# A change to a kernel

A Trainium2 kernel in Tile for eight cores. Each change is traced through the code before it is run; then its result is given, and at the end why.

## The inputs

From the reference program:

~~~python
D_MODEL = 1024
BATCH = 1
SEQ = 512
DEPTH = 1
MLA_HEADS = 8
MLA_Q_LORA = 256
MLA_KV_LORA = 256
MLA_NOPE = 64
MLA_ROPE = 32
MLA_V = 64
ROPE_THETA = 10000.0
DIL_PAIRS = ((128, 1), (512, 4), (2048, 16))
DIL_GROUPS = 3
DIL_HEADS_PER_GROUP = 4
DIL_HEAD_DIM = 128
DIL_HEADS = DIL_GROUPS * DIL_HEADS_PER_GROUP
MEM_LEN = 256
MEM_HEADS = 4
MEM_HEAD_DIM = 128
D_FF = 2816
N_BRANCHES = 3
Q_BLOCK = 128
EPS = 1e-5
ALPHA = (2 * DEPTH) ** 0.25
BETA = (8 * DEPTH) ** -0.25
MLA_OUT = MLA_HEADS * MLA_V
DIL_OUT = DIL_HEADS_PER_GROUP * DIL_HEAD_DIM
DIL_QKV = 3 * DIL_HEADS * DIL_HEAD_DIM
MEM_OUT = MEM_HEADS * MEM_HEAD_DIM
GATE_COLS = N_BRANCHES * D_MODEL
IN_SPLITS = (MLA_Q_LORA, MLA_KV_LORA, MLA_ROPE, DIL_QKV, MEM_OUT, GATE_COLS)
IN_COLS = MLA_Q_LORA + MLA_KV_LORA + MLA_ROPE + DIL_QKV + MEM_OUT + GATE_COLS
kernel_name = "hybrid_gated_mla_dilated_mem_encoder"
_first_inputs = setup_float32
_narrow_inputs = setup_float32
~~~

The reference program's inputs, by name, type and shape, before any split over the cores:

~~~text
x: bfloat16 [1, 512, 1024]
mem: bfloat16 [1, 256, 1024]
w_in: bfloat16 [1, 1024, 8736]
mla_q_norm: bfloat16 [1, 256]
mla_kv_norm: bfloat16 [1, 256]
w_uq: bfloat16 [1, 256, 768]
w_ukv: bfloat16 [1, 256, 1024]
w_mem_kv: bfloat16 [1, 1024, 1024]
w_br_mla: bfloat16 [1, 512, 1024]
w_br_dil: bfloat16 [1, 512, 1024]
w_br_mem: bfloat16 [1, 512, 1024]
w_o: bfloat16 [1, 1024, 1024]
ffn1_w_gate: bfloat16 [1, 1024, 2816]
ffn1_w_up: bfloat16 [1, 1024, 2816]
ffn1_w_down: bfloat16 [1, 2816, 1024]
ffn2_w_gate: bfloat16 [1, 1024, 2816]
ffn2_w_up: bfloat16 [1, 1024, 2816]
ffn2_w_down: bfloat16 [1, 2816, 1024]
ln1_g: bfloat16 [1, 1024]
ln1_b: bfloat16 [1, 1024]
ln2_g: bfloat16 [1, 1024]
ln2_b: bfloat16 [1, 1024]
ln3_g: bfloat16 [1, 1024]
ln3_b: bfloat16 [1, 1024]
~~~

## The kernel

This version passes the check below. Parts that the changes do not touch are left out, as marked.

~~~python
import contextlib
import numpy as np
import ml_dtypes
import concourse.bass as bass
from concourse.replica_groups import get_hbm_peer
from concourse import mybir
BF = mybir.dt.bfloat16
F32, FR = mybir.dt.float32, mybir.dt.float32r
I32 = mybir.dt.int32
AF = mybir.ActivationFunctionType
OP = mybir.AluOpType
AX = mybir.AxisListType
GROUPS = [list(range(8))]
ALPHA = 2.0 ** 0.25
EPS = 1e-5
CORE = ("core_a", "core_b", "hbm")
def input_shard_spec():
    return {
        "ffn1_w_gate": (None, None, CORE),
        "ffn1_w_up": (None, None, CORE),
        "ffn1_w_down": (None, CORE, None),
        "ffn2_w_gate": (None, None, CORE),
        "ffn2_w_up": (None, None, CORE),
        "ffn2_w_down": (None, CORE, None),
        "w_uq": (None, None, CORE),
        "w_ukv": (None, None, CORE),
    }
def _rope():
    pos = np.arange(512, dtype=np.float32)
    inv = (1.0 / (10000.0 ** (np.arange(0, 32, 2, dtype=np.float32) / 32))).astype(np.float32)
    ang = pos[:, None] * inv[None, :]
    cos, sin = np.cos(ang).T, np.sin(ang).T
    return np.concatenate([cos, cos, -sin, sin], 0).astype(np.float32)
def _tables():
# ... lines 35 to 56 left out
    for c in range(8):
        slopes[c, :, 0:3] = -sl[:, c // 2][None]
        slopes[c, 64 * (c % 2):64 * (c % 2) + 64, 3] = 0.5
    return tq, kown, lmat, dist.astype(ml_dtypes.bfloat16), slopes
def kernel(tc, ins, outs):
    nc = tc.nc
    V, S, G, PE, SP = nc.vector, nc.scalar, nc.gpsimd, nc.tensor, nc.sync
# ... lines 64 to 71 left out
    SYNC = mybir.DependencyInfo(mybir.DependencyClass.Sync, mybir.DependencyReason.DATA)
    with contextlib.ExitStack() as es:
        W = es.enter_context(tc.sbuf_pool(name="wts", bufs=1))
        A = es.enter_context(tc.sbuf_pool(name="acts", bufs=1))
        T = es.enter_context(tc.sbuf_pool(name="tmp", bufs=2))
        P = es.enter_context(tc.psum_pool(name="ps", bufs=1))
        es.enter_context(tc.manual_schedule())
        def mmp(shape=(128, 512), dt=F32, name="mm"):
            return P.tile(list(shape), dt, name=name, tag="mm", bufs=4)
        def accp(shape=(128, 512), dt=F32, name="acc"):
            return P.tile(list(shape), dt, name=name, tag="acc", bufs=2)
        def tpp(shape=(128, 1024), dt=BF, name="tp"):
            return P.tile(list(shape), dt, name=name, tag="tp", bufs=1)
        def stp(shape=(128, 512), dt=F32, name="st"):
            return P.tile(list(shape), dt, name=name, tag="st", bufs=1)
        def mm(o, lhsT, rhs, start, stop, **k):
            return PE.matmul(o, lhsT=lhsT, rhs=rhs, start=start, stop=stop, **k)
        def evac(eng, o, i, scale=None):
            if eng == "V":
                if scale is None:
                    return V.tensor_copy(o, i)
                return V.tensor_scalar(out=o, in0=i, scalar1=scale, scalar2=None, op0=OP.mult)
            if scale is None:
                return S.copy(o, i)
            return S.activation(o, i, AF.Copy, scale=scale)
        wsrc = W.tile([128, 512], BF, name="wsrc")
        V.memset(wsrc[:], 1.0)
        epst = W.tile([128, 1], F32, name="epst")
        V.memset(epst[:], EPS)
        def preload(func):
            d = T.tile([128, 1], F32, name="preload")
            S.activation(d[:], epst[:], func)
        def warm(n, cols=512):
            ps = mmp(name="warm")
            for i in range(n):
                mm(ps[:, :cols], wsrc[:, 0:128], wsrc[:, :cols], True, True)
        hold = []
        def load(o, i, **k):
            d = SP.dma_start(out=o, in_=i, **k)
            while hold:
                tc.add_manual_dep(d.ins, hold.pop().ins.name, SYNC)
            return d
        kp = "(k p) f -> p k f"
        x_nat = W.tile([128, 4, 1024], BF, name="x_nat", tag="xw")
        xv = ins["x"][0].rearrange("(t p) d -> p t d", p=128)
        wg1 = W.tile([128, 8, 352], BF, name="wg1", tag="wg")
        wu1 = W.tile([128, 8, 352], BF, name="wu1", tag="wu")
        cst = W.tile([128, 3, 128], BF, name="cst")
# ... lines 120 to 125 left out
        for k in range(2):
            load(wg1[:, 4 * k:4 * k + 4, :], ins["ffn1_w_gate"][0].rearrange(kp, k=8)[:, 4 * k:4 * k + 4, :])
        for k in range(2):
            load(wu1[:, 4 * k:4 * k + 4, :], ins["ffn1_w_up"][0].rearrange(kp, k=8)[:, 4 * k:4 * k + 4, :])
        load(x_nat[:, 2:4, :], xv[:, 2:4, :])
        pid = SP.partition_id()
        head = pid // 2
        half = pid % 2
        pid_v = V.partition_id()
        half_v = pid_v % 2
        srcs_g = (G.partition_id() // 2) % 2
        def load_down(i):
            wd = W.tile([128, 3, 1024], BF, name=f"wd{i}", tag="wd")
            src = ins[f"ffn{i}_w_down"][0]
            load(wd[:, 0:2, :], src[0:256, :].rearrange("(m p) d -> p m d", p=128))
            load(wd[0:96, 2, :], src[256:352, :])
            return wd
        wd1 = load_down(1)
        eyer = W.tile([128, 128], FR, name="eyer")
        lnt = W.tile([128, 6, 8], BF, name="lnt")
        ln_nat = W.tile([48, 128], BF, name="ln_nat")
        win = ins["w_in"][0].rearrange("(k p) c -> p k c", k=8)
        wdil = W.tile([128, 8, 9, 128], BF, name="wdil", tag="dw")
        dilv = win[:, :, 544:5152].rearrange("p k (g h c) -> p k g h c", g=9, h=4)
        def load_dil(*gs):
            for g in gs:
                load(wdil[:, :, g, :], dilv[:, :, g, bass.ds(head, 1), :])
        load_dil(3, 6, 0)
        for i in range(3):
            for k, nm in enumerate("gb"):
                load(ln_nat[16 * i + 8 * k:16 * i + 8 * k + 8, :], ins[f"ln{i + 1}_{nm}"][0].rearrange("(k p) -> k p", k=8))
        rs_in = [A.tile([128, 8, 8, 32], BF, name=f"rsin{h}") for h in range(2)]
        rs_out = [A.tile([128, 8, 8, 32], BF, name=f"rsout{h}") for h in range(2)]
        h1own = A.tile([128, 2, 8, 32], BF, name="h1own")
        h1all = A.tile([128, 2, 8, 8, 32], BF, name="h1all")
        CH = ((0, 32), (32, 64))
        h2own = [A.tile([128, 8, b - a], BF, name=f"h2own{a}") for a, b in CH]
        h2all = h1all
        h1flat = h1all[:].rearrange("p h r d j -> p (h r d j)")
        split = lambda t: [t[:].rearrange("p s d j -> p (s d j)")[:, 1024 * i:1024 * i + 1024].rearrange("p (s d j) -> p s d j", s=8, d=4) for i in range(2)]
        c_own = A.tile([128, 5, 64], BF, name="c_own")
        c_all = A.tile([128, 8, 5, 64], BF, name="c_all")
        g_in = [A.tile([128, 8, 3, 32], BF, name=f"g_in{c}") for c in range(2)]
        g_all = [A.tile([128, 8, 3, 32], BF, name=f"g_all{c}") for c in range(2)]
        x_in = [A.tile([128, 8, 3, 32], BF, name=f"x_in{c}") for c in range(2)]
        x_all = [A.tile([128, 8, 3, 32], BF, name=f"x_all{c}") for c in range(2)]
        f_in = [A.tile([128, 256], BF, name=f"f_in{a}") for a, b in CH]
        f_all = [h1flat[:, 2048 * c:2048 * c + 2048].rearrange("p (r f) -> p r f", r=8) for c in range(2)]
        km_own = A.tile([128, 2, 128], BF, name="km_own")
        km_rem = A.tile([128, 2, 128], BF, name="km_rem")
        shared = [km_rem[:]] + [t[:] for t in rs_out] + [h1all[:], c_all[:]] + [t[:] for t in g_all + x_all]
        cc = es.enter_context(tc.collective(replica_groups=GROUPS, shared_outs=shared, sems=22))
        sems = list(cc.sems)
        def xchg(o, i, acquire=None, **kw):
            sem = sems.pop(0)
            inc = cc.remote_dma_broadcast_einops(o, i, remote_sem=sem, **kw)
            cc.wait_inc(sem, inc, acquire=[o if acquire is None else acquire])
        def pair(o, i):
            sem = sems.pop(0)
            for arm in tc.SwitchCoreId([mybir.EngineType.Pool], n=128):
                peer = get_hbm_peer(arm.pa)
                inc = bin(peer.peer_dma_mask).count("1")
                cc.remote_dma(o, i, remote_sem=sem, pid=peer.peer_pid, routing_id=peer.peer_routing_id, dma_engine_mask=peer.peer_dma_mask)
            cc.wait_inc(sem, inc, acquire=[o])
        xT = W.tile([128, 8, 2, 8, 32], BF, name="xT", tag="xtw")
        def transpose_x(t, hs=(0, 1)):
            for h in hs:
                tp = P.tile([128, 4, 16, 8], BF, name="tpx", tag=("acc", "tp", "st", "acc")[2 * (t % 2) + h], bufs=(2, 1, 1, 2)[2 * (t % 2) + h])
                for d in range(4):
                    PE.transpose(tp[:, d], x_nat[:, t, 128 * (4 * h + d):128 * (4 * h + d) + 128], ident)
                evac("VS"[(h + t) % 2], xT[:, 4 * h:4 * h + 4, t // 2, :, 16 * (t % 2):16 * (t % 2) + 16].rearrange("p d r j -> p d j r"), tp[:])
        class Ffn:
            def __init__(f, n, rhs, wg, wu, wd, rin, rout):
                f.n, f.rhs, f.w, f.wd, f.rin, f.rout = n, rhs, (wg, wu), wd, rin, rout
                f.hT = T.tile([128, 3, 8 * n], BF, name="hT")
                f.vv = []
            def gates(f, parts=((0, 4, (0, 1, 2)), (4, 8, (0, 1, 2)))):
                f.ps = [mmp((128, 2, 8 * f.n)) for _ in range(3)]
                for d0, d1, ms in parts:
                    for m in ms:
                        k = 128 if m < 2 else 96
                        for dt in range(d0, d1):
                            mm(f.ps[m][:k, 0, :], f.w[0][:, dt, 128 * m:128 * m + k], f.rhs(dt), dt == 0, dt == 7)
                for m in range(3):
                    k = 128 if m < 2 else 96
                    th = T.tile([128, 8 * f.n], F32, name="th")
                    S.activation(th[:k], f.ps[m][:k, 0, :], AF.Tanh, scale=0.5)
                    vv = T.tile([128, 8 * f.n], F32, name="vv", bufs=3)
                    V.scalar_tensor_tensor(out=vv[:k], in0=th[:k], scalar=1.0, in1=f.ps[m][:k, 0, :], op0=OP.add, op1=OP.mult)
                    f.vv.append(vv)
            def up(f, m, act=True):
                k = 128 if m < 2 else 96
                ps = f.ps[m]
                for dt in range(8):
                    mm(ps[:k, 1, :], f.w[1][:, dt, 128 * m:128 * m + k], f.rhs(dt), dt == 0, dt == 7)
                if act:
                    f.act(m)
            def up_all(f):
                for d0 in (0, 4):
                    for m in range(3):
                        k = 128 if m < 2 else 96
                        for dt in range(d0, d0 + 4):
                            mm(f.ps[m][:k, 1, :], f.w[1][:, dt, 128 * m:128 * m + k], f.rhs(dt), dt == 0, dt == 7)
                for m in range(3):
                    f.act(m)
            def act(f, m):
                k = 128 if m < 2 else 96
                V.tensor_tensor(out=f.hT[:k, m, :], in0=f.vv[m][:k], in1=f.ps[m][:k, 1, :], op=OP.mult)
            def down(f, engs, mids={}):
                def part(ps, c, o, ms):
                    for m in ms:
                        k = 128 if m < 2 else 96
                        mm(ps[:, o, :, :], f.wd[:k, m, 128 * c:128 * c + 128], f.hT[:k, m, :], m == 0, m == 2)
                first = [mmp((128, 2, 8, f.n)) for _ in range(2)]
                for i in range(2):
                    part(first[i], 2 * i, 0, (0, 1))
                if -1 in mids:
                    mids[-1]()
                per = 8 // len(f.rin)
                for i, (e, d, n) in enumerate(zip(engs, (0, 2, 4, 6, 7), (2, 2, 2, 1, 1))):
                    ps = first[i] if i < 2 else mmp((128, n, 8, f.n))
                    for o in range(n):
                        part(ps, d + o, o, (2,) if i < 2 and o == 0 else (0, 1, 2))
                    h, d0 = d // per, d % per
                    last = evac(e, f.rin[h][:, :, d0:d0 + n, :], ps[:].rearrange("p d r j -> p r d j"), scale=0.25)
                    if d0 + n == per:
                        xchg(f.rout[h], f.rin[h], rearrange="R p S d j -> S p R d j")
                    if i in mids:
                        mids[i]()
                return last
        def rs_start(res, nd=8, pool=None):
            acc = (pool or accp)((128, nd, 32))
            mm(acc[:], eyer[:], res, True, False)
            return acc
        def rs_sum(acc, rout, start=False):
            for r in range(8):
                mm(acc[:], ident, rout[:, r], start and r == 0, r == 7)
        def rs_tree(rout, res):
            t4 = T.tile([128, 4, 8, 32], F32, name="t4", tag="sb", bufs=1)
            y = T.tile([128, 8, 32], F32, name="yt", bufs=1)
            def half(eng, d):
                for o, a, b in ((t4[:, :, d], rout[:, 0:4, d], rout[:, 4:8, d]), (t4[:, 0:2, d], t4[:, 0:2, d], t4[:, 2:4, d]), (t4[:, 0, d], t4[:, 0, d], t4[:, 1, d])):
                    eng.tensor_tensor(out=o, in0=a, in1=b, op=OP.add)
            def last():
                V.tensor_tensor(out=y[:], in0=res, in1=t4[:, 0], op=OP.add)
            return y, half, last
        class Ln:
            def __init__(f, idx, pieces=1):
                f.idx, f.n, f.np = idx, 32, 0
                f.t1 = T.tile([128, 8, 32], F32, name="ln_t1")
                f.ysq = T.tile([128, 8, 32], BF, name="ysq")
                f.ybf = T.tile([128, 8, 32], BF, name="ybf")
                f.nd = 8 // pieces
            def add(f, y, psum=True, eng=V):
                sl = slice(f.nd * f.np, f.nd * f.np + f.nd)
                f.np += 1
                f.y = y
                if psum:
                    V.tensor_copy(f.t1[:, sl], y)
                    f.y, y = f.t1[:], f.t1[:, sl]
                S.activation(f.ysq[:, sl], y, AF.Square)
                eng.tensor_copy(f.ybf[:, sl], y)
            def stats(f):
                f.st = stp((128, 2, f.n))
                for k, src in enumerate((f.ybf, f.ysq)):
                    for dt in range(8):
                        mm(f.st[:, k, :], ones_d, src[:, dt, :], dt == 0, dt == 7)
            def finish(f, outv):
                f.part1()
                f.part2()
                f.scale()
                return f.shift(outv)
            def part1(f, pool=False):
                n = f.n
                var = T.tile([128, n], F32, name="var")
                musq = T.tile([128, n], F32, name="musq")
                f.rstd = T.tile([128, n], F32, name="rstd")
                if not pool:
# ... lines 304 to 307 left out
                    V.tensor_tensor(out=f.t1[:], in0=f.t1[:], in1=f.gb(0), op=OP.mult)
                    return
                mean = T.tile([128, n], F32, name="meansb")
                V.tensor_copy(mean[:], f.st[:, 0, :])
# ... lines 312 to 319 left out
            def part2(f):
                V.reciprocal(f.rstd[:], f.rstd[:])
            def bc(f, a):
                return a.unsqueeze(1).to_broadcast([128, 8, f.n])
            def gb(f, k):
                return lnt[:, 2 * f.idx + k, :].unsqueeze(2).to_broadcast([128, 8, f.n])
            def scale(f, sl=slice(0, 8), eng=V):
                eng.tensor_tensor(out=f.t1[:, sl], in0=f.t1[:, sl], in1=f.bc(f.rstd[:])[:, sl], op=OP.mult)
            def shift(f, outv, sl=slice(0, 8), eng=V):
                return eng.tensor_tensor(out=outv, in0=f.t1[:, sl], in1=f.gb(1)[:, sl], op=OP.add)
            def copy32(f, out32):
                G.tensor_tensor(out=f.t1[:], in0=f.t1[:], in1=f.gb(1), op=OP.add)
                G.tensor_scalar(out=out32, in0=f.t1[:], scalar1=ALPHA, scalar2=None, op0=OP.mult)
        class LnTok:
            def __init__(f):
                f.ysq = T.tile([128, 8, 32], BF, name="ysq")
                f.ybf = T.tile([128, 8, 32], BF, name="ybf")
                f.tp = tpp((128, 2, 128))
                f.st = stp((128, 2, 32))
                f.stt = T.tile([128, 2, 32], F32, name="stt")
            def add(f, d0, ys):
                nd = ys[0].shape[1]
                n = len(ys)
                for i in range(n):
                    sl = slice(d0 + nd * i, d0 + nd * i + nd)
                    V.tensor_copy(f.ybf[:, sl], ys[i][:])
                    S.activation(f.ysq[:, sl], ys[i][:], AF.Square)
            def stats(f):
                for k, src in enumerate((f.ybf, f.ysq)):
                    for dt in range(8):
                        mm(f.st[:, k, :], ones_d, src[:, dt, :], dt == 0, dt == 7)
                for dt in range(8):
                    q, e = dt // 2, dt % 2
                    PE.transpose(f.tp[32 * q:32 * q + 32, e, :], f.ybf[:, dt, :], ident)
            def part1(f):
                nv = T.tile([128, 1], F32, name="nvar")
                f.rstd = T.tile([128, 1], F32, name="rstd1")
                f.t1 = T.tile([128, 256], F32, name="ln_t1")
                V.transpose(out=f.stt[:].rearrange("p k t -> p (k t)"), in_=f.st[:].rearrange("p k t -> p (k t)"))
                m = f.stt[:, 0, 0:1]
                V.scalar_tensor_tensor(out=nv[:], in0=m, scalar=m, in1=f.stt[:, 1, 0:1], op0=OP.mult, op1=OP.subtract)
                S.activation(f.rstd[:], nv[:], AF.Sqrt, bias=epst[:], scale=-1.0)
                V.scalar_tensor_tensor(out=f.t1[:], in0=f.tp[:].rearrange("p a b -> p (a b)"), scalar=m, in1=gbt[:, 0, :], op0=OP.subtract, op1=OP.mult)
                V.reciprocal(f.rstd[:], f.rstd[:])
            def store(f, c, q0, nq):
                ps = slice(32 * q0, 32 * (q0 + nq))
                i = V.scalar_tensor_tensor(out=f_in[c][ps], in0=f.t1[ps], scalar=f.rstd[ps, 0:1], in1=gbt[ps, 1, :], op0=OP.mult, op1=OP.add)
                f.send(c, q0, nq)
                return i
            def send(f, c, q0, nq):
                ps = slice(32 * q0, 32 * (q0 + nq))
                xchg(f_all[c][ps], f_in[c][ps], repeat="R t f -> S t R f")
            def out(f, c, q0, nq):
                load(ov[c, q0:q0 + nq], f_all[c][32 * q0:32 * (q0 + nq)])
        ov = out[0].rearrange("(h j r) (q d) -> h q j r d", h=2, r=8, q=4)
        gbt = W.tile([128, 2, 256], BF, name="gbt")
        h1f = A.tile([128, 8, 64], FR, name="h1f")
        h2f = [A.tile([128, 8, b - a], FR, name=f"h2f{a}") for a, b in CH]
        xoT = A.tile([128, 8, 64], FR, name="xoT")
        warm(5)
        for h in range(2):
            transpose_x(0, (h,))
            transpose_x(1, (h,))
        fA = Ffn(32, lambda dt: xT[:, dt, 0], wg1, wu1, wd1, [rs_in[0][:]], [rs_out[0][:]])
        fA.gates(((0, 4, (0, 1)), (4, 8, (0, 1)), (0, 8, (2,))))
        fA.up_all()
        transpose_x(2)
        transpose_x(3)
        rsA = fA.down("VSVVS")
        for h in range(2):
            V.tensor_scalar(out=xoT[:, :, 32 * h:32 * h + 32], in0=xT[:, :, h, bass.ds(pid_v, 1), :].rearrange("p d r j -> p d (r j)"), scalar1=ALPHA, scalar2=None, op0=OP.mult)
        fB = Ffn(32, lambda dt: xT[:, dt, 1], wg1, wu1, wd1, [rs_in[1][:]], [rs_out[1][:]])
        fB.gates()
        preload(AF.Sqrt)
        accA = accp((128, 8, 32))
        rs_sum(accA, rs_out[0][:], True)
        yA = T.tile([128, 8, 32], F32, name="yt", bufs=1)
        V.tensor_tensor(out=yA[:], in0=xoT[:, :, 0:32], in1=accA[:], op=OP.add)
# ... lines 398 to 406 left out
        fB.up(1)
        lnA.part2()
        lnA.scale()
        fB.up(2)
        h1A = lnA.shift(h1own[:, 0])
        xchg(h1all[:, 0], h1own[:, 0], repeat="R p d j -> S p R d j")
        lnA.copy32(h1f[:, :, 0:32])
        rsB = fB.down("SVSVS")
        accB = rs_start(xoT[:, :, 32:64])
        hold.append(rsA)
        wmq = W.tile([128, 8, 128], BF, name="wmq")
        load_dil(1, 2)
        load(wmq[:], win[:, :, 5152:5664].rearrange("p k (h c) -> p k h c", h=4)[:, :, bass.ds(head, 1), :])
        load_dil(4)
        cng = W.tile([128, 4], BF, name="cng")
        load(cng[:, 0:2], ins["mla_q_norm"][0].rearrange("(k p) -> p k", p=128), allow_slow_non_contiguous=True)
        load(cng[:, 2:4], ins["mla_kv_norm"][0].rearrange("(k p) -> p k", p=128), allow_slow_non_contiguous=True)
        kcs = W.tile([128, 64], F32, name="kcs")
        load(kcs[64:128, :], kown_d[bass.ds(pid, 1), :, :])
        lm = W.tile([128, 64], F32, name="lm")
        load(lm[64:128, :], lmat_d[64:128, :])
        mem_nat = A.tile([128, 1024], BF, name="mem_nat")
        load(mem_nat[:], ins["mem"][0][bass.ds(half * 128, 128), :])
        hold.append(h1A)
        load_dil(5)
        hold.append(rsB)
        wc = W.tile([128, 8, 576], BF, name="wc", tag="cw")
        load(wc[:, 0:4, 0:544], win[:, 0:4, 0:544])
        load(wc[:, 4:8, 0:544], win[:, 4:8, 0:544])
        tqs = W.tile([128, 512], F32, name="tqs")
        wgt = W.tile([128, 8, 384], BF, name="wgt")
        for k in range(2):
            load(wgt[:, 4 * k:4 * k + 4], win[:, 4 * k:4 * k + 4, 5664:8736].rearrange("p k (r c) -> p k r c", r=8)[:, :, bass.ds(pid, 1), :])
        h1sel = A.tile([128, 2, 8, 2, 2, 32], BF, name="h1sel", tag="hs")
        qT = A.tile([128, 4, 2, 2, 64], BF, name="qT")
        kT = A.tile([128, 2, 2, 2, 2, 32], BF, name="kT")
        kv0T = A.tile([128, 2, 2, 256], BF, name="kv0T")
        v0 = A.tile([128, 4, 128], BF, name="v0")
        v12 = A.tile([128, 2, 2, 128], BF, name="v12")
        def select(hf):
            hv = h1all[:, hf].rearrange("p (u s b) d j -> p u s b d j", u=2, s=2)
            for u in range(2):
                V.tensor_copy(h1sel[:, :, :, hf, u, :], hv[:, u, bass.ds(half_v, 1), :, :, :].rearrange("p s b d j -> p (s b) d j"))
        def proj_kv0(hf, eng):
            pk = mmp((128, 2, 256))
            for k in range(2):
                for dt in range(8):
                    mm(pk[:, k, :], wdil[:, dt, 3 + 3 * k, :], h1all[:, hf, :, dt, :], dt == 0, dt == 7)
            evac(eng, kv0T[:, :, hf, :], pk[:])
        def proj_q(hf, pq, q):
            for dt in range(8):
                mm(pq[:, q, :], wdil[:, dt, q, :] if q < 3 else wmq[:, dt, :], h1sel[:, :, dt, hf].rearrange("p b u j -> p b (u j)"), dt == 0, dt == 7)
        def evac_q(hf, pq, eng):
            evac(eng, qT[:, :, hf], pq[:].rearrange("p q (b f) -> p q b f", b=2), scale=128.0 ** -0.5)
        def proj_k(hf, eng):
            pk = mmp((128, 2, 128))
            for g in range(2):
                for dt in range(8):
                    mm(pk[:, g, :], wdil[:, dt, 4 + g, :], h1sel[:, :, dt, hf].rearrange("p b u j -> p b (u j)"), dt == 0, dt == 7)
            evac(eng, kT[:, :, :, hf].rearrange("p q b u j -> p q b (u j)"), pk[:].rearrange("p q (b f) -> p q b f", b=2))
        def gate_mm(pg, hf, b, d0):
            for dt in range(d0, d0 + 4):
                mm(pg[:], wgt[:, dt, 128 * b:128 * b + 128], h1all[:, hf, :, dt, :], dt == 0, dt == 7)
        def gate_act(pg, hf, b):
            return lambda: S.activation(g_in[hf][:, :, b, :], pg[:], AF.Tanh, scale=0.5)
        def proj_gate(hf, b):
            pg = mmp((128, 8, 32))
            gate_mm(pg, hf, b, 0)
            gate_mm(pg, hf, b, 4)
            return gate_act(pg, hf, b)
        def send_g(hf):
            f = lambda t: t[:].rearrange("p s b j -> p s (b j)")
            xchg(f(g_all[hf]), f(g_in[hf]), rearrange="R p S f -> S p R f", acquire=g_all[hf][:])
        select(0)
        proj_kv0(0, "S")
        pq = mmp((128, 4, 128))
        proj_q(0, pq, 0)
        rs_sum(accB, rs_out[1][:])
        lnB = Ln(0)
        lnB.add(accB[:])
        proj_q(0, pq, 1)
        proj_q(0, pq, 2)
        lnB.stats()
        h1B = lnB.finish(h1own[:, 1])
        proj_q(0, pq, 3)
        evac_q(0, pq, "S")
        proj_k(0, "S")
        xchg(h1all[:, 1], h1own[:, 1], repeat="R p d j -> S p R d j")
        G.tensor_copy(wc[:, :, 544:560], wc[:, :, 528:544])
        G.tensor_copy(wc[:, :, 560:576], wc[:, :, 512:528])
        G.memset(tqs[0:64, :], 96.0 ** -0.5)
        lnB.copy32(h1f[:, :, 32:64])
        memT = A.tile([128, 8, 128], BF, name="memT")
        for h in range(2):
            tp = P.tile([128, 4, 128], BF, name="tpm", tag="mm", bufs=4)
            for d in range(4):
                PE.transpose(tp[:, d, :], mem_nat[:, 128 * (4 * h + d):128 * (4 * h + d) + 128], ident)
            evac("SV"[h], memT[:, 4 * h:4 * h + 4, :], tp[:])
        pc = stp((128, 5, 64))
        for t in range(5):
            k = 128 if t < 4 else 64
            o = pc[:, t, :] if t < 4 else pc[64:128, t, :]
            for dt in range(8):
                mm(o, wc[:, dt, 128 * t:128 * t + k], h1own[:, :, dt, :], dt == 0, dt == 7)
        c32 = A.tile([128, 4, 64], F32, name="c32")
        csq = A.tile([128, 4, 64], BF, name="csq")
        S.activation(csq[:], pc[:, 0:4, :], AF.Square)
        kt = A.tile([128, 64], F32, name="kt")
        V.tensor_tensor(out=kt[64:128, :], in0=pc[64:128, 4, :], in1=kcs[64:128, :], op=OP.mult)
        V.tensor_tensor(out=c32[:], in0=pc[:, 0:4, :], in1=cng[:].unsqueeze(2).to_broadcast([128, 4, 64]), op=OP.mult)
        pg0 = mmp((128, 8, 32))
        gate_mm(pg0, 0, 0, 0)
# ... lines 519 to 525 left out
        crs = A.tile([128, 128], F32, name="crs")
        S.activation(crs[:].rearrange("p (q j) -> p q j", q=2), pst[:, 0:2, :], AF.Sqrt, bias=epst[:])
        S.copy(c_own[64:128, 4, :], pst[64:128, 2, :])
        xchg(c_all[64:128, :, 4, :], c_own[64:128, 4, :], repeat="R p j -> S p R j")
        V.reciprocal(crs[:], crs[:])
        for q in range(2):
            cd = V.tensor_tensor(out=c_own[:, 2 * q:2 * q + 2, :], in0=c32[:, 2 * q:2 * q + 2, :],
                                 in1=crs[:, 64 * q:64 * q + 64].unsqueeze(1).to_broadcast([128, 2, 64]), op=OP.mult)
        xchg(c_all[:, :, 0:4, :], c_own[:, 0:4, :], repeat="R p t j -> S p R t j")
        hold.append(h1B)
        wuq = W.tile([128, 2, 128], BF, name="wuq")
        load(wuq[:, :, 0:96], ins["w_uq"][0].rearrange("(k p) c -> p k c", p=128))
        wukv = W.tile([128, 2, 128], BF, name="wukv")
        load(wukv[:], ins["w_ukv"][0].rearrange("(k p) c -> p k c", p=128))
        load(tqs[64:128, :], tq_d[:])
        load_dil(7)
        hold.append(cd)
        slp = W.tile([128, 4], F32, name="slp")
        load(slp[:], slopes_d[bass.ds(pid, 1), :, :])
        dists = W.tile([128, 1152], BF, name="dists")
        load(dists[:], dist_d[bass.ds(half, 1), :, :])
        wmem = W.tile([128, 8, 2, 128], BF, name="wmem")
        memv = ins["w_mem_kv"][0].rearrange("(k p) (t h c) -> p k t h c", k=8, t=2, h=4)
        for t in range(2):
            load(wmem[:, :, t, :], memv[:, :, t, bass.ds(head, 1), :])
        load_dil(8)
        wbd = [W.tile([128, 4, 1024], BF, name="wbdil", tag="xtw"), W.tile([128, 4, 1024], BF, name="wbmem", tag="cw")]
        load(wbd[0][:], ins["w_br_dil"][0].rearrange("(h p) c -> p h c", p=128))
        load(wbd[1][:], ins["w_br_mem"][0].rearrange("(h p) c -> p h c", p=128))
        wbm = W.tile([128, 4, 1024], BF, name="wbm", tag="xw")
        wbmv = ins["w_br_mla"][0].rearrange("(h p) c -> p h c", p=128)
        load(wbm[:, 0:2, :], wbmv[:, 0:2, :])
        wo = W.tile([128, 8, 1024], BF, name="wo", tag="dw")
        wov = ins["w_o"][0].rearrange("(k p) c -> p k c", p=128)
        ga += [proj_gate(0, 1), proj_gate(0, 2)]
        preload(AF.Tanh)
# ... lines 562 to 568 left out
        qx = A.tile([128, 512], FR, name="qx")
        kx = A.tile([128, 512], FR, name="kx")
        vx = A.tile([128, 4, 2, 64], BF, name="vx")
        ps = mmp()
        for k in range(2):
            mm(ps[:], wuq[:, k, :], c_all[:, :, k, :], k == 0, k == 1)
        rj = lambda t, c: t[:].rearrange("p (r c j) -> p r c j", r=8, c=2)[:, :, c]
        for c in range(2):
            V.tensor_tensor(out=qx[:, 256 * c:256 * c + 256].rearrange("p (r j) -> p r j", r=8), in0=rj(ps, c), in1=rj(tqs, c), op=OP.mult)
        ps = mmp()
        for k in range(2):
            mm(ps[0:64, :], wukv[:, k, 0:64], c_all[:, :, 2 + k, :], k == 0, k == 1)
        S.copy(kx[0:64, :], ps[0:64, :])
        V.tensor_copy(kx[64:128, :].rearrange("p (r j) -> p r j", r=8), c_all[64:128, :, 4, :])
        ps = mmp((128, 4, 64))
        for t in range(4):
            for e in range(2):
                for k in range(2):
                    mm(ps[64 * e:64 * e + 64, t, :], c_all[:, 2 * t + e, 2 + k, :], wukv[:, k, 64:128], k == 0, k == 1)
        V.tensor_copy(vx[:, :, 0, :], ps[:])
        S.copy(vx[:, :, 1, :], ps[:])
        bias = A.tile([128, 1152], F32, name="bias")
        class Mla:
            def __init__(f, c, t):
                f.c, f.t = c, t
            def s1(f):
                f.ps = mmp()
                mm(f.ps[:], qx[:, 256 * f.c + 128 * f.t:256 * f.c + 128 * f.t + 128], kx[:], True, True)
            def s2(f):
                nm = T.tile([128, 1], F32, name="nm")
                V.tensor_reduce(out=nm[:], in_=f.ps[:], axis=AX.X, op=OP.max, negate=True)
                f.pr = T.tile([128, 512], BF, name="pr", bufs=3)
                f.den = T.tile([128, 1], F32, name="den", bufs=3)
                S.activation(f.pr[:], f.ps[:], AF.Exp, bias=nm[:], accum_out=f.den[:])
            def s4(f):
                rd = T.tile([128, 1], F32, name="rd")
                V.reciprocal(rd[:], f.den[:])
                V.tensor_scalar(out=f.pr[:], in0=f.pr[:], scalar1=rd[:], scalar2=None, op0=OP.mult)
            def s5(f, eng="S"):
                tp = tpx((128, 4, 128))
                for k in range(4):
                    PE.transpose(tp[:, k, :], f.pr[:, 128 * k:128 * k + 128], ident)
                f.pT = T.tile([128, 4, 128], BF, name="pT")
                evac(eng, f.pT[:], tp[:])
            def s7(f):
                po = accp((128, 128))
                for k in range(4):
                    mm(po[:], vx[:, k].rearrange("p e c -> p (e c)"), f.pT[:, k, :], k == 0, k == 3)
                f.last = S.activation(x_in[f.c][:, 4 * f.t:4 * f.t + 4, 2, :], po[:].rearrange("p (r j) -> p r j", r=4), AF.Copy, scale=slp[:, 3:4])
        class Dil:
            def __init__(f, c):
                f.c = c
            def s1(f):
                c = f.c
                f.ps0, f.ps1 = mmp(), mmp()
                q = lambda g: qT[:, g, c].rearrange("p b f -> p (b f)")
                mm(f.ps0[:], q(0), kv0T[:, 0].rearrange("p h f -> p (h f)"), True, True)
                for g in range(2):
                    for b in range(2):
                        mm(f.ps1[64 * b:64 * b + 64, 128 * g:128 * g + 128], qT[:, 1 + g, c, b], kT[:, g, b].rearrange("p h u j -> p (h u j)"), True, True)
            def s1m(f):
                for i, t in enumerate((km_own, km_rem)):
                    mm(f.ps1[:, 256 + 128 * i:384 + 128 * i], qT[:, 3, f.c].rearrange("p b f -> p (b f)"), t[:, 0, :], True, True)
            def s2(f):
                c = f.c
                sb = T.tile([128, 768], F32, name="sb", bufs=1)
                mx = T.tile([128, 4], F32, name="mx")
                nx = T.tile([128, 1], F32, name="nx")
                V.tensor_tensor_reduce(out=sb[:, 0:512], in0=f.ps0[:], in1=bias[:, 256 * (1 - c):256 * (1 - c) + 512], scale=1.0, scalar=-3.0e38, op0=OP.add, op1=OP.max, accum_out=mx[:, 0:1])
                gk = lambda a: a.rearrange("p (g k) -> p g k", g=2)
                V.tensor_tensor_reduce(out=gk(sb[:, 512:768]), in0=gk(f.ps1[:, 0:256]), in1=gk(bias[:, 768:1152])[:, :, 64 * (1 - c):64 * (1 - c) + 128], scale=1.0, scalar=mx[:, 0:1], op0=OP.add, op1=OP.max, accum_out=mx[:, 1:2])
                V.tensor_scalar(out=nx[:], in0=mx[:, 1:2], scalar1=-1.0, scalar2=None, op0=OP.mult)
                f.pr = T.tile([128, 1024], BF, name="prd")
                f.den = T.tile([128, 2], F32, name="dend")
                S.activation(f.pr[:, 0:768], sb[:], AF.Exp, bias=nx[:], accum_out=f.den[:, 0:1])
            def s2m(f):
                nxm = T.tile([128, 1], F32, name="nxm")
                V.tensor_reduce(out=nxm[:], in_=f.ps1[:, 256:512], axis=AX.X, op=OP.max, negate=True)
                S.activation(f.pr[:, 768:1024], f.ps1[:, 256:512], AF.Exp, bias=nxm[:], accum_out=f.den[:, 1:2])
            def s4(f, i=0):
                sl = (slice(0, 768), slice(768, 1024))[i]
                rd = T.tile([128, 1], F32, name="rdd")
                V.reciprocal(rd[:], f.den[:, i:i + 1])
                V.tensor_scalar(out=f.pr[:, sl], in0=f.pr[:, sl], scalar1=rd[:], scalar2=None, op0=OP.mult)
            def s5(f):
                tp = tpx((128, 6, 128))
                for k in range(6):
                    PE.transpose(tp[:, k, :], f.pr[:, 128 * k:128 * k + 128], ident)
                f.pT = T.tile([128, 6, 128], BF, name="pTd")
                evac("V", f.pT[:], tp[:])
            def s5m(f):
                tp = tpx((128, 2, 128))
                for k in range(2):
                    PE.transpose(tp[:, k, :], f.pr[:, 768 + 128 * k:896 + 128 * k], ident)
                f.pTm = T.tile([128, 2, 128], BF, name="pTm")
                evac("S", f.pTm[:], tp[:])
            def s7(f):
# ... lines 666 to 672 left out
                for k in range(2):
                    mm(po[:, 1], (km_own, km_rem)[k][:, 1, :], f.pTm[:, k, :], k == 0, k == 1)
                xv = x_in[f.c][:].rearrange("p (u s b) x j -> p u s b x j", u=2, s=2)
                for x in range(2):
                    f.last = evac("V", xv[:, :, bass.ds(half_v, 1), :, x, :].rearrange("p u s b j -> p (u s) b j"), po[:, x].rearrange("p b u j -> p u b j"), scale=0.5)
        def send_x(c):
            f = lambda t: t[:].rearrange("p s x j -> p s (x j)")
            xchg(f(x_all[c]), f(x_in[c]), rearrange="R p S f -> S p R f", acquire=x_all[c][:])
        def fill_gate(b):
            proj_gate(1, b)()
            if b == 2:
                send_g(1)
        pqs = []
        def fill_q(q):
            if q == 0:
                pqs.append(mmp((128, 4, 128)))
            proj_q(1, pqs[0], q)
            if q == 3:
                evac_q(1, pqs[0], "V")
        def fill_k():
            proj_k(1, "V")
            tp = mmp((128, 4, 128), BF)
            for k in range(4):
                PE.transpose(tp[:, k, :], kv0T[:, 1, k // 2, 128 * (k % 2):128 * (k % 2) + 128], ident)
            evac("V", v0[:], tp[:])
        def fill_v12():
            pv = []
            for b in range(2):
                pv.append(accp((128, 2, 128)))
                for dt in range(8):
                    mm(pv[b][:].rearrange("p g c -> p (g c)"), h1sel[:, b, dt].rearrange("p h u j -> p (h u j)"), wdil[:, dt, 7:9, :], dt == 0, dt == 7)
            return lambda: [evac("V", v12[:, b], pv[b][:]) for b in range(2)]
        def fill_bias(c, eng):
            for g, (lo, hi) in enumerate((((256, 768), (832, 960), (1024, 1152)), ((0, 256), (768, 832), (960, 1024)))[c]):
                if eng is S:
                    S.activation(bias[:, lo:hi], dists[:, lo:hi], AF.Copy, scale=slp[:, g:g + 1])
                else:
                    eng.tensor_scalar(out=bias[:, lo:hi], in0=dists[:, lo:hi], scalar1=slp[:, g:g + 1], scalar2=None, op0=OP.mult)
        def fill_mem():
            ps = mmp((128, 2, 128))
            for dt in range(8):
                mm(ps[:, 0, :], wmem[:, dt, 0, :], memT[:, dt, :], dt == 0, dt == 7)
            for dt in range(8):
                mm(ps[:, 1, :], memT[:, dt, :], wmem[:, dt, 1, :], dt == 0, dt == 7)
            evac("S", km_own[:], ps[:])
            pair(km_rem[:], km_own[:])
        tpi = [0]
        def tpx(shape):
            tpi[0] += 1
            return P.tile(list(shape), BF, name="tpa", tag=("tp", "st")[tpi[0] % 2], bufs=1)
        fill_bias(0, S)
        for c in range(2):
            G.memset(x_in[c][:], 0.0)
        fill_bias(1, G)
        gy = [A.tile([128, 2, 8, 32], F32, name=f"gy{c}", tag=("hs", f"gy{c}")[c]) for c in range(2)]
        mrg = [A.tile([128, 8, 32], BF, name=f"mrg{c}") for c in range(2)]
        asel = [A.tile([128, 4, 2, 32], BF, name=f"asel{c}") for c in range(2)]
        msel = [A.tile([128, 4, 32], BF, name=f"msel{c}") for c in range(2)]
        def pick(c):
            G.tensor_copy(asel[c][:], x_all[c][:].rearrange("p (h s) x j -> p h s x j", s=2)[:, :, bass.ds(srcs_g, 1), 0:2, :].rearrange("p h s x j -> p h (s x) j"))
            mv = x_all[c][:, :, 2, :].rearrange("p (h e) j -> p h e j", e=2)
            G.tensor_tensor(out=msel[c][:], in0=mv[:, :, 0, :], in1=mv[:, :, 1, :], op=OP.add)
        def branch(w, src, pool):
            ps = pool((128, 8, 32))
            for c in range(8):
                for h in range(4):
                    mm(ps[:, c, :], w[:, h, 128 * c:128 * c + 128], src[:, h], h == 0, h == 3)
            return ps
        def branches(c, pools):
            return [branch(w, src, p) for w, src, p in zip((wbd[0], wbd[1], wbm), (asel[c][:, :, 0], asel[c][:, :, 1], msel[c]), pools)]
        def gating(c, ps):
            gv = g_all[c][:].rearrange("p r k j -> p (r k) j").rearrange("p (b d) j -> p b d j", b=3)
            y = gy[c]
            gated = lambda o, b, p: V.scalar_tensor_tensor(out=o, in0=gv[:, b], scalar=1.0, in1=p[:], op0=OP.add, op1=OP.mult)
            gated(y[:, 0], 1, ps[0])
            yield
            gated(y[:, 1], 2, ps[1])
            yield
            V.tensor_tensor(out=y[:, 0], in0=y[:, 0], in1=y[:, 1], op=OP.add)
            gated(y[:, 1], 0, ps[2])
            V.tensor_tensor(out=mrg[c][:], in0=y[:, 0], in1=y[:, 1], op=OP.add)
            yield
        def w_out(c, acc, d0, n):
            for dt in range(n):
                for ct in range(8):
                    mm(acc[:, dt, :], wo[:, ct, 128 * (d0 + dt):128 * (d0 + dt) + 128], mrg[c][:, ct], False, dt == n - 1 and ct == 7)
        MA0, MA1, DA, MB0, DB, MB1 = Mla(0, 0), Mla(0, 1), Dil(0), Mla(1, 0), Dil(1), Mla(1, 1)
        def start(it):
            it.s1()
            it.s2()
# ... lines 763 to 787 left out
        pick(0)
        hold.append(DA.last)
        load(wbm[:, 2:4, :], wbmv[:, 2:4, :])
        for h in range(2):
# ... lines 792 to 822 left out
        wg2 = W.tile([128, 8, 352], BF, name="wg2", tag="wg")
        wu2 = W.tile([128, 8, 352], BF, name="wu2", tag="wu")
# ... lines 825 to 856 left out
        F = [Ffn(32, lambda dt, c=c: h2all[:, c, :, dt, :], wg2, wu2, wd2,
                 [rs_in[0][:]] if c == 0 else split(rs_in[1]), [rs_out[0][:]] if c == 0 else split(rs_out[1])) for c in range(2)]
        o30 = A.tile([128, 8, 32], BF, name="o30")
# ... lines 860 to 877 left out
        y, half, last = rs_tree(rs_out[0][:], h2f[0][:])
# ... lines 879 to 909 left out
~~~

## The check

Each version is built for the chip and then run in the instruction-level simulator with its race detector on. The run must end, and the outputs must be finite and agree with the reference within bounds. A version can fail by a data race, a semaphore race, a deadlock, NaN or inf, wrong values, a read of memory that it has not written, or a refusal by the build. The simulator fills memory that was never written with NaN and refuses most reads of bytes that still belong to an earlier tile. Tile gives a tile its slot at its first write; tiles of one tag take their slots in the order in which the code first writes them, while other ready work may be reordered; a deadlock over slots is found when the kernel is built.

## Change 1, to the kernel above

~~~diff
--- before.py
+++ after.py
@@ -145,12 +145,22 @@
         lnt = W.tile([128, 6, 8], BF, name="lnt")
         ln_nat = W.tile([48, 128], BF, name="ln_nat")
         win = ins["w_in"][0].rearrange("(k p) c -> p k c", k=8)
-        wdil = W.tile([128, 8, 9, 128], BF, name="wdil", tag="dw")
-        dilv = win[:, :, 544:5152].rearrange("p k (g h c) -> p k g h c", g=9, h=4)
-        def load_dil(*gs):
-            for g in gs:
-                load(wdil[:, :, g, :], dilv[:, :, g, bass.ds(head, 1), :])
-        load_dil(3, 6, 0)
+        wdA = W.tile([128, 2, 6, 4, 128], BF, name="wdA", tag="dw")
+        wdB = W.tile([128, 2, 2, 4, 128], BF, name="wdB")
+        wdC = W.tile([128, 2, 4, 4, 128], BF, name="wdC")
+        hw = ins["w_in"][0].rearrange("(s k p) c -> p s k c", s=2, k=4)
+        dilh = hw[:, :, :, 544:5152].rearrange("p s k (g h c) -> p s k g h c", g=9, h=4)
+        mqh = hw[:, :, :, 5152:5664].rearrange("p s k (h c) -> p s k h c", h=4)
+        memh = ins["w_mem_kv"][0].rearrange("(s k p) (t h c) -> p s k t h c", s=2, k=4, t=2, h=4)
+        def load_half(t, i, src):
+            load(t[:, bass.ds(half, 1), i].unsqueeze(3), src)
+        def load_dil(t, i, *gs):
+            for n, g in enumerate(gs):
+                load_half(t, i + n, dilh[:, bass.ds(half, 1), :, g, bass.ds(head, 1), :])
+        def wk(t, i, dt):
+            return t[:, dt // 4, i, dt % 4, :]
+        load_dil(wdA, 0, 3, 6, 0, 1, 2)
+        load_half(wdA, 5, mqh[:, bass.ds(half, 1), :, bass.ds(head, 1), :])
         for i in range(3):
             for k, nm in enumerate("gb"):
                 load(ln_nat[16 * i + 8 * k:16 * i + 8 * k + 8, :], ins[f"ln{i + 1}_{nm}"][0].rearrange("(k p) -> k p", k=8))
@@ -173,20 +183,23 @@
         f_all = [h1flat[:, 2048 * c:2048 * c + 2048].rearrange("p (r f) -> p r f", r=8) for c in range(2)]
         km_own = A.tile([128, 2, 128], BF, name="km_own")
         km_rem = A.tile([128, 2, 128], BF, name="km_rem")
-        shared = [km_rem[:]] + [t[:] for t in rs_out] + [h1all[:], c_all[:]] + [t[:] for t in g_all + x_all]
-        cc = es.enter_context(tc.collective(replica_groups=GROUPS, shared_outs=shared, sems=22))
+        shared = [km_rem[:], wdA[:], wdB[:], wdC[:]] + [t[:] for t in rs_out] + [h1all[:], c_all[:]] + [t[:] for t in g_all + x_all]
+        cc = es.enter_context(tc.collective(replica_groups=GROUPS, shared_outs=shared, sems=25))
         sems = list(cc.sems)
         def xchg(o, i, acquire=None, **kw):
             sem = sems.pop(0)
             inc = cc.remote_dma_broadcast_einops(o, i, remote_sem=sem, **kw)
             cc.wait_inc(sem, inc, acquire=[o if acquire is None else acquire])
-        def pair(o, i):
+        def pair(views):
             sem = sems.pop(0)
             for arm in tc.SwitchCoreId([mybir.EngineType.Pool], n=128):
                 peer = get_hbm_peer(arm.pa)
                 inc = bin(peer.peer_dma_mask).count("1")
+                o, i = views(arm.logical % 2)
                 cc.remote_dma(o, i, remote_sem=sem, pid=peer.peer_pid, routing_id=peer.peer_routing_id, dma_engine_mask=peer.peer_dma_mask)
-            cc.wait_inc(sem, inc, acquire=[o])
+            return lambda a: cc.wait_inc(sem, inc, acquire=[a])
+        def share(t):
+            pair(lambda h: (t[:, h], t[:, h]))(t[:])
         xT = W.tile([128, 8, 2, 8, 32], BF, name="xT", tag="xtw")
         def transpose_x(t, hs=(0, 1)):
             for h in hs:
@@ -386,6 +399,9 @@
         transpose_x(2)
         transpose_x(3)
         rsA = fA.down("VSVVS")
+        share(wdA)
+        hold.append(rsA)
+        load_dil(wdB, 0, 4, 5)
         for h in range(2):
             V.tensor_scalar(out=xoT[:, :, 32 * h:32 * h + 32], in0=xT[:, :, h, bass.ds(pid_v, 1), :].rearrange("p d r j -> p d (r j)"), scalar1=ALPHA, scalar2=None, op0=OP.mult)
         fB = Ffn(32, lambda dt: xT[:, dt, 1], wg1, wu1, wd1, [rs_in[1][:]], [rs_out[1][:]])
@@ -410,14 +426,10 @@
         fB.up(2)
         h1A = lnA.shift(h1own[:, 0])
         xchg(h1all[:, 0], h1own[:, 0], repeat="R p d j -> S p R d j")
+        share(wdB)
         lnA.copy32(h1f[:, :, 0:32])
         rsB = fB.down("SVSVS")
         accB = rs_start(xoT[:, :, 32:64])
-        hold.append(rsA)
-        wmq = W.tile([128, 8, 128], BF, name="wmq")
-        load_dil(1, 2)
-        load(wmq[:], win[:, :, 5152:5664].rearrange("p k (h c) -> p k h c", h=4)[:, :, bass.ds(head, 1), :])
-        load_dil(4)
         cng = W.tile([128, 4], BF, name="cng")
         load(cng[:, 0:2], ins["mla_q_norm"][0].rearrange("(k p) -> p k", p=128), allow_slow_non_contiguous=True)
         load(cng[:, 2:4], ins["mla_kv_norm"][0].rearrange("(k p) -> p k", p=128), allow_slow_non_contiguous=True)
@@ -427,16 +439,18 @@
         load(lm[64:128, :], lmat_d[64:128, :])
         mem_nat = A.tile([128, 1024], BF, name="mem_nat")
         load(mem_nat[:], ins["mem"][0][bass.ds(half * 128, 128), :])
-        hold.append(h1A)
-        load_dil(5)
-        hold.append(rsB)
         wc = W.tile([128, 8, 576], BF, name="wc", tag="cw")
         load(wc[:, 0:4, 0:544], win[:, 0:4, 0:544])
+        hold.append(h1A)
         load(wc[:, 4:8, 0:544], win[:, 4:8, 0:544])
+        hold.append(rsB)
         tqs = W.tile([128, 512], F32, name="tqs")
         wgt = W.tile([128, 8, 384], BF, name="wgt")
         for k in range(2):
             load(wgt[:, 4 * k:4 * k + 4], win[:, 4 * k:4 * k + 4, 5664:8736].rearrange("p k (r c) -> p k r c", r=8)[:, :, bass.ds(pid, 1), :])
+        load_dil(wdC, 0, 7, 8)
+        for t in range(2):
+            load_half(wdC, 2 + t, memh[:, bass.ds(half, 1), :, t, bass.ds(head, 1), :])
         h1sel = A.tile([128, 2, 8, 2, 2, 32], BF, name="h1sel", tag="hs")
         qT = A.tile([128, 4, 2, 2, 64], BF, name="qT")
         kT = A.tile([128, 2, 2, 2, 2, 32], BF, name="kT")
@@ -451,18 +465,18 @@
             pk = mmp((128, 2, 256))
             for k in range(2):
                 for dt in range(8):
-                    mm(pk[:, k, :], wdil[:, dt, 3 + 3 * k, :], h1all[:, hf, :, dt, :], dt == 0, dt == 7)
+                    mm(pk[:, k, :], wk(wdA, k, dt), h1all[:, hf, :, dt, :], dt == 0, dt == 7)
             evac(eng, kv0T[:, :, hf, :], pk[:])
         def proj_q(hf, pq, q):
             for dt in range(8):
-                mm(pq[:, q, :], wdil[:, dt, q, :] if q < 3 else wmq[:, dt, :], h1sel[:, :, dt, hf].rearrange("p b u j -> p b (u j)"), dt == 0, dt == 7)
+                mm(pq[:, q, :], wk(wdA, 2 + q, dt), h1sel[:, :, dt, hf].rearrange("p b u j -> p b (u j)"), dt == 0, dt == 7)
         def evac_q(hf, pq, eng):
             evac(eng, qT[:, :, hf], pq[:].rearrange("p q (b f) -> p q b f", b=2), scale=128.0 ** -0.5)
         def proj_k(hf, eng):
             pk = mmp((128, 2, 128))
             for g in range(2):
                 for dt in range(8):
-                    mm(pk[:, g, :], wdil[:, dt, 4 + g, :], h1sel[:, :, dt, hf].rearrange("p b u j -> p b (u j)"), dt == 0, dt == 7)
+                    mm(pk[:, g, :], wk(wdB, g, dt), h1sel[:, :, dt, hf].rearrange("p b u j -> p b (u j)"), dt == 0, dt == 7)
             evac(eng, kT[:, :, :, hf].rearrange("p q b u j -> p q b (u j)"), pk[:].rearrange("p q (b f) -> p q b f", b=2))
         def gate_mm(pg, hf, b, d0):
             for dt in range(d0, d0 + 4):
@@ -492,6 +506,7 @@
         evac_q(0, pq, "S")
         proj_k(0, "S")
         xchg(h1all[:, 1], h1own[:, 1], repeat="R p d j -> S p R d j")
+        share(wdC)
         G.tensor_copy(wc[:, :, 544:560], wc[:, :, 528:544])
         G.tensor_copy(wc[:, :, 560:576], wc[:, :, 512:528])
         G.memset(tqs[0:64, :], 96.0 ** -0.5)
@@ -538,17 +553,11 @@
         wukv = W.tile([128, 2, 128], BF, name="wukv")
         load(wukv[:], ins["w_ukv"][0].rearrange("(k p) c -> p k c", p=128))
         load(tqs[64:128, :], tq_d[:])
-        load_dil(7)
         hold.append(cd)
         slp = W.tile([128, 4], F32, name="slp")
         load(slp[:], slopes_d[bass.ds(pid, 1), :, :])
         dists = W.tile([128, 1152], BF, name="dists")
         load(dists[:], dist_d[bass.ds(half, 1), :, :])
-        wmem = W.tile([128, 8, 2, 128], BF, name="wmem")
-        memv = ins["w_mem_kv"][0].rearrange("(k p) (t h c) -> p k t h c", k=8, t=2, h=4)
-        for t in range(2):
-            load(wmem[:, :, t, :], memv[:, :, t, bass.ds(head, 1), :])
-        load_dil(8)
         wbd = [W.tile([128, 4, 1024], BF, name="wbdil", tag="xtw"), W.tile([128, 4, 1024], BF, name="wbmem", tag="cw")]
         load(wbd[0][:], ins["w_br_dil"][0].rearrange("(h p) c -> p h c", p=128))
         load(wbd[1][:], ins["w_br_mem"][0].rearrange("(h p) c -> p h c", p=128))
@@ -700,7 +709,7 @@
             for b in range(2):
                 pv.append(accp((128, 2, 128)))
                 for dt in range(8):
-                    mm(pv[b][:].rearrange("p g c -> p (g c)"), h1sel[:, b, dt].rearrange("p h u j -> p (h u j)"), wdil[:, dt, 7:9, :], dt == 0, dt == 7)
+                    mm(pv[b][:].rearrange("p g c -> p (g c)"), h1sel[:, b, dt].rearrange("p h u j -> p (h u j)"), wdC[:, dt // 4, 0:2, dt % 4, :], dt == 0, dt == 7)
             return lambda: [evac("V", v12[:, b], pv[b][:]) for b in range(2)]
         def fill_bias(c, eng):
             for g, (lo, hi) in enumerate((((256, 768), (832, 960), (1024, 1152)), ((0, 256), (768, 832), (960, 1024)))[c]):
@@ -711,11 +720,11 @@
         def fill_mem():
             ps = mmp((128, 2, 128))
             for dt in range(8):
-                mm(ps[:, 0, :], wmem[:, dt, 0, :], memT[:, dt, :], dt == 0, dt == 7)
+                mm(ps[:, 0, :], wk(wdC, 2, dt), memT[:, dt, :], dt == 0, dt == 7)
             for dt in range(8):
-                mm(ps[:, 1, :], memT[:, dt, :], wmem[:, dt, 1, :], dt == 0, dt == 7)
+                mm(ps[:, 1, :], memT[:, dt, :], wk(wdC, 3, dt), dt == 0, dt == 7)
             evac("S", km_own[:], ps[:])
-            pair(km_rem[:], km_own[:])
+            pair(lambda h: (km_rem[:], km_own[:]))(km_rem[:])
         tpi = [0]
         def tpx(shape):
             tpi[0] += 1
~~~

### Trace

1. Hunks in order.
 - Load block: `wdil` becomes `wdA` (tag "dw"), `wdB`, `wdC`. `load_half` writes one half of axis 1. `wk` indexes the result.
 - Collective: three tiles join `shared`, and `sems` goes from 22 to 25. `pair` takes a view function and returns the wait, and `share` is new.
 - After `fA.down`: `share(wdA)`, hold of `rsA`, load of `wdB`.
 - After the `h1all[:, 0]` exchange: `share(wdB)`. The old loads and `wmq` go.
 - The `h1A` and `rsB` holds move, and `wdC` is loaded after `wgt`.
 - The projections read through `wk`.
 - `share(wdC)` follows the `h1all[:, 1]` exchange.
 - `load_dil(7)`, `load_dil(8)` and `wmem` go.
 - `fill_v12` and `fill_mem` read `wdC`, and the `km` pair call is reworded.

2. Do the load shapes agree? `t[:, bass.ds(half, 1), i]` is [128,1,4,128], and `.unsqueeze(3)` makes it [128,1,4,1,128]. The source `dilh[:, ds, :, g, ds, :]` drops g and is also [128,1,4,1,128]. `mqh` has axes p s k h c and gives the same. `memh` drops t and gives the same. The partition step is dim 0 on the SBUF side, and the dynamic offset is within the row. The innermost run is 128 bf16 elements. The shapes are equal.

3. Does the row split keep the contraction order? The old form is row = 128k + p with k from 0 to 7. The new `(s k p)` with k=4 is row = 512s + 128k + p. For dt = 0, `wk` takes s=0, k=0, rows 0 to 127. For dt = 5 it takes s=1, k=1, rows 640 to 767. For dt = 7 it takes s=1, k=3, rows 896 to 1023. These match `h1all[..., dt, :]`, and `memh` splits in the same way.

4. Do the slot numbers match the groups? `load_dil(wdA, 0, 3, 6, 0, 1, 2)` puts g=3 in 0, g=6 in 1 and g=0,1,2 in 2,3,4; `mqh` goes to 5. `proj_kv0` formerly read `3 + 3 * k` and now reads slots 0 and 1, so it keeps groups 3 and 6. `proj_q` reads `2 + q`, and q=3 reaches slot 5. `proj_k` reads `wdB` slots 0 and 1, groups 4 and 5. `fill_v12` reads `wdC` 0:2, groups 7 and 8. `fill_mem` reads 2 as keys and 3 as values, with `memh` t=0 and t=1. Every index lands on its former weights.

5. Is `wdC[:, dt // 4, 0:2, dt % 4, :]` a legal moving operand? It is [128,2,128] with steps 512 and 1 inside the partition. That is 256 columns, against the flattened 256-column output. The row is 2·4·4·128 = 4096 elements, so no step leaves it.

6. Who writes the other half? On a core with half 0, SP writes `wdA[:, 0]`. `share` calls `pair(lambda h: (t[:, h], t[:, h]))`, and in each arm `views(arm.logical % 2)` gives the sender's own half as both source and remote destination. The sender's half 0 lands at offset 0 of the peer, which loaded only half 1. Two questions follow: does the peer have the same `head`, and is `arm.logical % 2` the same as `half = pid % 2`? `km_rem` already relies on the HBM peer holding the other `mem` half for the same head, so the pair is 2k and 2k+1. The name `logical` read against `pid` gives the same parity; the builder's definition is not printed. With that reading the remote write and the local load touch disjoint bytes.

7. Can the remote DMA send before the local loads have landed? The Trainium skill's DMA page says that issue order does not order two DMAs and that only the completion semaphore shows data landed. Here `remote_dma` reads `t[:, h]` of a tile the SP loads wrote, a read-after-write dependency on the tile, for which a wait is generated. The dynamic half of the load can only widen that dependency.

8. Are the consumers ordered after the remote arrival? `pair` returns `lambda a: cc.wait_inc(sem, inc, acquire=[a])`, called at once with `t[:]`, so the acquire covers the whole tile. `share(wdA)` stands before `proj_kv0(0, "S")`. `share(wdB)` stands before `proj_k(0, "S")`. `share(wdC)` stands before `fill_mem` and `fill_v12` can run. Each share pops its own semaphore, so no two transfers mix counts. Three new pops meet three more semaphores, and the `km` pair keeps its one pop.

9. Can a peer write before the receiver's tile exists? All three tiles are in `shared_outs`, as `km_rem` is. `wdA` is already being loaded when the collective is entered, which can delay readiness until those SP loads end. Those loads depend on no Pool work, so that delay is finite.

10. Queue cycles: SP order is `wdA`, ln loads, `wdB` behind `rsA`, `cng` and the constants, first half of `wc`, second half behind `h1A`, `wgt` behind `rsB`, then `wdC`. Through the hold on its loads, `share(wdB)` needs only `rsA`, met by `fA.down`. `share(wdC)` needs `rsB` and `h1A`, both emitted earlier than it and needing nothing from it. On Pool each send precedes its own wait, and both cores of a pair run the same order. `G.tensor_copy(wc...)` now follows the `wdC` wait and needs `wc`, which is earlier on SP. No wait closes a ring.

11. Slot reuse: `wo` has tag "dw" and is loaded after `wdA`. The last readers of `wdA` are the matmuls of `proj_kv0(1)` and `proj_q(1)`. The peer's write finished before the acquire, which precedes those matmuls, so no remote write can land on `wo`. The local send's read of `wdA` is an accessor of that tile, so the release follows it too. `wdA` is the one shared tile in view whose slot is reused. Any touch of shared tiles at collective exit is not shown and is not guessed at.

12. Space: "dw" falls from 18432 to 16384 B (`wo`, 8·1024·2). `wdB` adds 4096 and `wdC` 8192; `wmq` frees 2048 and `wmem` 4096. Net growth is 4096 B per partition, small, and the total cannot be formed with lines left out.

13. Removed loads and holds: `rsA` is consumed by `wdB`, `h1A` by the second half of `wc`, `rsB` by `wgt`, `h1B` by `wuq`, `cd` by `slp`. None is left dangling. `half` and `head` are defined before `load_half` uses them. No DMA transpose appears in the printed lines, so the remote-write hang condition of the Trainium skill's hang page has no partner.

14. Weighing: no fault closes on a line. The riskiest new access is the matmuls' read of the half that the peer wrote, closed by `share`'s `(t[:])` acquire of the whole tile before the first `wk` read. Remaining doubt lies in `wdA` being shared and slot-reused, in `arm.logical`, and in the 4 KiB of growth. The forecast is a pass.

Verdict before the run: it passes the check (chance of passing: 74 in 100).

### Result

The version passed the check.

## Why change 1 passed

A near version read memory that it had not written, or went out of bounds:

~~~text
concourse.bass_interp.WorkerFailure: Worker process crashed during simulation: 1 (exit code 1), 2 (exit code 1), 3 (exit code 1), 4 (exit code 1), 5 (exit code 1), 6 (exit code 1), 7 (exit code 1), 8 (exit code 1)
Worker 1 raised RuntimeError: Attempt to read data for sbuf tensor wdB_139 (id: 17) accessed memory that's uninitialized
(The other workers' errors are in this exception's `raised`, and on stderr.)
~~~

From that version to this one:

~~~diff
--- before.py
+++ after.py
@@ -401,4 +401,6 @@
         rsA = fA.down("VSVVS")
         share(wdA)
+        hold.append(rsA)
+        load_dil(wdB, 0, 4, 5)
         for h in range(2):
             V.tensor_scalar(out=xoT[:, :, 32 * h:32 * h + 32], in0=xT[:, :, h, bass.ds(pid_v, 1), :].rearrange("p d r j -> p d (r j)"), scalar1=ALPHA, scalar2=None, op0=OP.mult)
@@ -429,6 +431,4 @@
         rsB = fB.down("SVSVS")
         accB = rs_start(xoT[:, :, 32:64])
-        hold.append(rsA)
-        load_dil(wdB, 0, 4, 5)
         cng = W.tile([128, 4], BF, name="cng")
         load(cng[:, 0:2], ins["mla_q_norm"][0].rearrange("(k p) -> p k", p=128), allow_slow_non_contiguous=True)
~~~

The change could most easily have broken at `share(wdB)`. It sends `t[:, h]`, so `cc.remote_dma` reads the half that `load_dil(wdB, 0, 4, 5)` writes. Tile tracks read-after-write by the access history of the code, so the load must be written above the send.

Here `hold.append(rsA)` and `load_dil(wdB, 0, 4, 5)` stand straight after `share(wdA)`, and `share(wdB)` comes later, after the `h1all[:, 0]` exchange. `share(wdA)` and `share(wdC)` also stand below their loads.

The near version had the `wdB` load below `accB = rs_start(...)`, that is, after `share(wdB)`. The send then had no load of `wdB` above it to depend on, and that load could only be ordered after it. The message, "Attempt to read data for sbuf tensor wdB_139 ... uninitialized", names the tile but not the reader; in the printed lines the send is the only reader of `wdB` that stands above the load there. Moving the two lines up is the whole difference.

The arriving half is protected separately. `cc.wait_inc(sem, inc, acquire=[a])` holds no engine, but `a` is the whole tile, so later matmuls through `wk` wait for the peer's count. The ordering of a read behind earlier writes comes from Tile's access history, and the run agrees.

The trace in hindsight. The forecast was right. Step 7 decided it, but only in part: it spoke of "a tile the SP loads wrote" without checking that each load stands above its `share`, which is exactly where the near version failed. Step 10 says that `share(wdB)` needs only `rsA`, and never checks that the load is written above the send.

Step 10 is false in "On Pool each send precedes its own wait" and "now follows the `wdC` wait": `wait_inc` here executes nothing. The Pool copies follow the send, not a wait; the send itself needs the `wdC` loads.

Step 11 names `proj_kv0(1)`, whose call is not printed. Steps 6 and 9 leaned on `arm.logical` and on collective entry, both unprinted. The pass settles those doubts and the 4096 B of growth for the simulator and build; a chip run is not run.

To carry over. When a tile is loaded locally and then sent to a peer, check for each such tile that its load is written above the send, since Tile orders a read only behind writes already in the code; a hold on the load does not replace that position.
